# A change to a kernel

A Trainium2 kernel in raw Bass. Each change is traced through the code before it is run; then its result is given, and at the end why.

## The inputs

From the reference program:

~~~python
D_MODEL = 1024
BATCH = 1
SEQ = 512
DEPTH = 2
MLA_HEADS = 8
MLA_NOPE = 64
MLA_ROPE = 32
MLA_V = 64
Q_LORA = 256
KV_LORA = 256
DIFF_HEADS = 4
DIFF_D = 64
D_FF = 4 * D_MODEL
MLA_WIDTH = MLA_HEADS * MLA_V
DIFF_WIDTH = DIFF_HEADS * 2 * DIFF_D
D_MIX = MLA_WIDTH + DIFF_WIDTH
OFF_CQ = 0
OFF_CKV = OFF_CQ + Q_LORA
OFF_KR = OFF_CKV + KV_LORA
OFF_DQ = OFF_KR + MLA_ROPE
OFF_DK = OFF_DQ + DIFF_HEADS * 2 * DIFF_D
OFF_DV = OFF_DK + DIFF_HEADS * 2 * DIFF_D
P_IN = OFF_DV + DIFF_HEADS * 2 * DIFF_D
Q_BLOCK = 128
ROPE_THETA = 10000.0
EPS = 1e-6
SUBLN_EPS = 1e-5
kernel_name = "hybrid_mla_diffattn_alibi_encoder"
_drawn_inputs = setup_inputs
def setup_inputs(seed: int = 0) -> dict:
    key = jax.random.key(seed)
    ks = jax.random.split(key, 18)
    f32 = jnp.float32
    L = DEPTH
    def w(k, shape, fan_in):
        return jax.random.normal(k, shape, f32) * (fan_in ** -0.5)
    def gain(k, shape):
        return 1.0 + 0.01 * jax.random.normal(k, shape, f32)
    return {
        "x": jax.random.normal(ks[0], (BATCH, SEQ, D_MODEL), f32),
        "w_in": w(ks[1], (L, D_MODEL, P_IN), D_MODEL),
        "g_mix": gain(ks[2], (L, D_MODEL)),
        "g_q": gain(ks[3], (L, Q_LORA)),
        "g_kv": gain(ks[4], (L, KV_LORA)),
        "w_uq": w(ks[5], (L, Q_LORA, MLA_HEADS * (MLA_NOPE + MLA_ROPE)), Q_LORA),
        "w_ukv": w(ks[6], (L, KV_LORA, MLA_HEADS * (MLA_NOPE + MLA_V)), KV_LORA),
        "lam_q1": 0.1 * jax.random.normal(ks[7], (L, DIFF_D), f32),
        "lam_k1": 0.1 * jax.random.normal(ks[8], (L, DIFF_D), f32),
        "lam_q2": 0.1 * jax.random.normal(ks[9], (L, DIFF_D), f32),
        "lam_k2": 0.1 * jax.random.normal(ks[10], (L, DIFF_D), f32),
        "g_sub": gain(ks[11], (L, 2 * DIFF_D)),
        "w_out": w(ks[12], (L, D_MIX, D_MODEL), D_MIX),
        "g_mlp": gain(ks[13], (L, D_MODEL)),
        "w_up": w(ks[14], (L, D_MODEL, D_FF), D_MODEL),
        "w_down": w(ks[15], (L, D_FF, D_MODEL), D_FF),
        "g_final": gain(ks[16], (D_MODEL,)),
    }
def setup_inputs(seed=0):
    import zlib
    import numpy as np
    out = dict(_drawn_inputs(seed))
    spreads = {}
    factors = {'g_mix': 5.301,
     'g_q': 8.0,
     'g_kv': 8.0,
     'lam_q2': 4.606,
     'g_sub': 26.975,
     'g_mlp': 5.051,
     'g_final': 32.244}
    for name, (base, spread) in spreads.items():
        noise = np.random.default_rng([zlib.crc32(name.encode()), seed]).standard_normal(out[name].shape)
        drawn = base * np.exp(spread * noise) if base else spread * noise
        out[name] = __import__('jax').numpy.asarray(drawn.astype(out[name].dtype))
    for name, factor in factors.items():
        out[name] = (out[name] * factor).astype(out[name].dtype)
    return out
~~~

## The kernel

This version passes the check below. Parts that the changes do not touch are left out, as marked.

~~~python
import math
from contextlib import ExitStack
import concourse.bass as bass
from concourse import mybir
F32 = mybir.dt.float32
F32R = mybir.dt.float32r
ALU = mybir.AluOpType
ACT = mybir.ActivationFunctionType
AX_X = mybir.AxisListType.X
P = 128
SEQ, D_MODEL, DEPTH = 512, 1024, 2
KD = D_MODEL // P
TT = SEQ // P
MLA_HEADS, NOPE, ROPE, MLA_V = 8, 64, 32, 64
LORA = 256
KC = LORA // P
DIFF_HEADS, DIFF_D = 4, 64
D_FF = 4 * D_MODEL
QK = NOPE + ROPE
DIFF_W = DIFF_HEADS * 2 * DIFF_D
OFF_CQ, OFF_CKV, OFF_KR = 0, LORA, 2 * LORA
OFF_DQ = OFF_KR + ROPE
OFF_DK = OFF_DQ + DIFF_W
OFF_DV = OFF_DK + DIFF_W
P_IN = OFF_DV + DIFF_W
EPS, SUBLN_EPS = 1e-6, 1e-5
ROPE_THETA = 10000.0
FC = 4
CHUNKS = D_FF // (FC * P)
BLK = 1024
NEGD = SEQ + (TT - 1) * P
C_TABQ, C_TABK, C_NEGD = 0, SEQ, 2 * SEQ
C_SIGN = C_NEGD + NEGD
C_INIT = C_SIGN + DEPTH
C_GSC = C_INIT + DEPTH
C_W = C_GSC + DEPTH
G_MIX, G_MLP = 0, DEPTH * KD
G_FINAL = 2 * DEPTH * KD
G_Q = G_FINAL + KD
G_KV = G_Q + DEPTH * KC
G_SUB = G_KV + DEPTH * KC
G_ROWS = G_SUB + DEPTH
SLOPES = [2.0 ** (-8.0 * (h + 1) / DIFF_HEADS) for h in range(DIFF_HEADS)]
DSTEPS = DIFF_HEADS * TT
MSTEPS = MLA_HEADS * TT
STEPS = DSTEPS + MSTEPS
LATENT_USES = ["cq0", "cq1", "ckv0", "ckv1", "kr"]
HEAD_USES = [f"{d}{g}" for g in range(DIFF_HEADS) for d in ("dk", "dq")]
FIRST_USES = HEAD_USES[:3]
def fillers():
    fill = {n: [] for n in range(STEPS)}
    fill[0].append(("dq1", range(0, KD)))
    for g in range(2, DIFF_HEADS):
        n = TT * (g - 2) + 1
        for use in (f"dk{g}", f"dq{g}"):
            fill[n].append((use, range(0, KD // 2)))
            fill[n + 1].append((use, range(KD // 2, KD)))
            n += 2
    for tt in range(TT):
        fill[DSTEPS - 7 + tt].append((f"v{tt}", range(KC)))
    fill[DSTEPS - 3] += [("kp0", range(KC)), ("q0", range(KC))]
    fill[DSTEPS - 2] += [("q1", range(KC))]
    for hd in range(MLA_HEADS - 2):
        n = DSTEPS + 1 + TT * hd
        if hd % 2 == 0:
            fill[n + 2].append((f"kp{hd // 2 + 1}", range(KC)))
        fill[n].append((f"q{hd + 2}", range(KC)))
    for j, (a, b) in enumerate(OUTD_STEPS):
        fill[a].append((f"outd{j}", range(0, 2)))
        fill[b].append((f"outd{j}", range(2, TT)))
    return fill
OUTD_STEPS = [(23, 24), (27, 28), (31, 32), (35, 36), (39, 40), (41, 42), (43, 44), (45, 46)]
FILL = fillers()
def ended(n):
    if n not in FILL:
        return []
    return [u for u, part in FILL[n] if part[-1] == {"o": TT, "d": KD}.get(u[0], KC) - 1]
FILL_USES = [u for n in range(STEPS) for u in ended(n)]
LAST_Q = f"q{MLA_HEADS - 1}"
HALVES = list(range(KD // 2, KD)) + list(range(KD // 2))
OUTM_USES = [f"outm{j}" for j in HALVES]
def mlp_order():
    order = [("up", 0)]
    for c in range(CHUNKS):
        if c + 1 < CHUNKS:
            order.append(("up", c + 1))
        order.append(("down", c))
    return order
MLP_USES = [f"{kind}{c}_{i}" for kind, c in mlp_order() for i in range(FC if kind == "up" else KD)]
EARLY_USES = LATENT_USES + FIRST_USES + FILL_USES
USES = EARLY_USES + OUTM_USES + MLP_USES
USE = {u: k for k, u in enumerate(USES)}
BANK = {}
for names, banks in ((EARLY_USES, (0, 1)), (OUTM_USES + MLP_USES, (0, 1, 2, 3))):
    for k, u in enumerate(names):
        BANK[u] = banks[k % len(banks)]
NTH = {}
BANK_USES = [0] * 4
# ... lines 99 to 101 left out
MISC = ["mix_c", "mix_b", "q_c", "q_b", "kv_c", "kv_b"]
# ... lines 103 to 105 left out
MISC_AT = {m: k for k, m in enumerate(MISC)}
BLOCKS = [(u, 0) for u in LATENT_USES] + [("dv", b) for b in range(TT)] + [(u, 0) for u in HEAD_USES]
# ... lines 108 to 111 left out
BLOCK_AT = {b: k for k, b in enumerate(BLOCKS)}
NBLK = len(BLOCKS)
STAGES = 2
RING = 4
SLOTS = RING + 1
OUTD_AT, OUTM_AT = BLOCK_AT[("outd", 0)], BLOCK_AT[("outm", 2)]
SLOT = [b % RING if b < OUTD_AT else
# ... lines 119 to 121 left out
STAGE = [b % STAGES for b in range(NBLK)]
assert (NBLK - OUTM_AT) % RING == 0
assert SLOT[BLOCK_AT[("ukv", 0)]] == RING - 1
def previous(b, slots=SLOT):
    before = [a for a in range(b) if slots[a] == slots[b]]
    if before:
        return before[-1]
    return max(a for a in range(NBLK) if slots[a] == slots[b]) - NBLK
CHAIN = 3 + DSTEPS
def trunk(nc, x, w_in, g_mix, g_q, g_kv, w_uq, w_ukv, lam_q1, lam_k1, lam_q2, lam_k2,
          g_sub, w_out, g_mlp, w_up, w_down, g_final, cst, out):
    at_byte = [16512]
    def place(name, shape, dt, at=None):
        size = 4 * int(math.prod(shape[1:]))
        if at is None:
            at = at_byte[0]
            at_byte[0] += -(-size // 32) * 32
        return nc.alloc_sbuf_tensor_at(name, shape, dt, offset=at)
# ... lines 140 to 151 left out
    q_hi = place("q_hi", [P, 2, SEQ], F32R, region + 16 * kb)
    q_lo = place("q_lo", [P, 2, SEQ], F32R, region + 20 * kb)
# ... lines 154 to 173 left out
    tmp_y = place("tmp_y", [P, 2, SEQ], F32)
# ... lines 175 to 193 left out
    tabq = consts[:, C_TABQ:C_TABQ + SEQ]
    tabk = consts[:, C_TABK:C_TABK + SEQ]
    sign = consts[0:4, C_SIGN:C_SIGN + DEPTH]
    with ExitStack() as ctx:
        bank = [ctx.enter_context(nc.psum_tensor(f"bank{b}", [P, SEQ], F32)) for b in range(8)]
        MISC_BANK, SC_BANKS, TR_BANKS, DV_BANKS = bank[5], bank[2:5], bank[6:8], [bank[2], bank[3], bank[6], bank[7]]
        per_layer, counters = {}, []
        def counter(name, per):
            sem = ctx.enter_context(nc.semaphore(name))
            per_layer[id(sem)] = per
            counters.append(sem)
            return sem
        def once(name):
            return ctx.enter_context(nc.semaphore(name))
        stage_full = [once(f"stage_full{s}") for s in range(STAGES)]
        w_hi_made, w_lo_made = counter("w_hi_made", NBLK), counter("w_lo_made", NBLK)
        proj_done = counter("proj_done", len(USES))
# ... lines 211 to 213 left out
        sq_ready, ss_acc = counter("sq_ready", 2 * KD + 2 * KC), counter("ss_acc", 2 * KD + 2 * KC)
# ... lines 215 to 218 left out
        d_hi_made, d_lo_made = counter("d_hi_made", 2 * DIFF_HEADS), counter("d_lo_made", 2 * DIFF_HEADS)
        dv_done, dv_hi_made, dv_lo_made = (counter(n, TT) for n in ("dv_done", "dv_hi_made", "dv_lo_made"))
        v_hi_made, k_hi_made = counter("v_hi_made", TT), counter("k_hi_made", MLA_HEADS)
        qf_ready, q_hi_made, q_lo_made = (counter(n, MLA_HEADS) for n in ("qf_ready", "q_hi_made", "q_lo_made"))
# ... lines 223 to 228 left out
        o_hi_made, o_lo_made = counter("o_hi_made", KD), counter("o_lo_made", KD)
# ... lines 230 to 235 left out
        def val(sem, l, k):
            return (l + 1) * per_layer[id(sem)] + k
        def freed(use):
            return bank_free[BANK[use]]
        def read_out(l, use):
            return freed(use), val(freed(use), l, NTH[use] + 1)
        def taken(l, use):
            return freed(use), val(freed(use), l, NTH[use])
        def stream_ready(l, j):
            return read_out(l - 1, f"down{CHUNKS - 1}_{j}")
# ... lines 246 to 261 left out
        def staged(l, b):
            s = STAGE[b]
            return stage_full[s], (l * STAGE.count(s) + STAGE[:b].count(s) + 1) * 16
        def o_tile(n):
            if n < DIFF_HEADS:
                return dq_hi[:, n, :], dq_lo[:, n, :]
            return u_hi[:, n - DIFF_HEADS, :], u_low(n - DIFF_HEADS)
        def e_slot(t):
            return e_t[:, t, :] if t < 4 else e_x[:, t - 4, :]
        def u_low(k):
            return u_lo[:, (k + KD // 2) % KD, :]
        def layers(eng):
            return range(DEPTH)
        def cols(tile, base, l, per=1):
            return tile[:, bass.ds(l * per + base, 1)]
# ... lines 277 to 348 left out
            def power(l, m, k, dst):
                pool.wait_ge(misc_free, val(misc_free, l, m + 1))
                nc.gpsimd.tensor_tensor(dst[:, :], rc[:, :], mhalf[:, :], ALU.pow).then_inc(pow_done, 1)
# ... lines 352 to 360 left out
        def _(act):
# ... lines 362 to 371 left out
            def split(l, b):
                s, r = SLOT[b], STAGE[b]
                act.wait_ge(*staged(l, b))
                act.wait_ge(*block_used(l, previous(b)))
                hi, st, parts = block_parts(b)
                for d, f, n in parts:
                    last = nc.scalar.activation(hi(w_hi, s)[:, :, d:d + n], st(r)[:, :, f:f + n], ACT.Copy)
                last.then_inc(w_hi_made, 1)
            def square(l, n, src):
                act.wait_ge(ss_acc, val(ss_acc, l, n - 1))
                nc.scalar.activation(tmp_s[:, n % 2, :], src, ACT.Square).then_inc(sq_ready, 1)
            def exp_diff(l, e, i):
                act.wait_ge(sc_free, val(sc_free, l, e + 1))
                t = e % 6
                nc.scalar.activation(e_slot(t), e_slot(t), ACT.Exp, scale=-1.0, bias=nmx[:, t:t + 1],
                                     accum_out=rsum[:, t:t + 1]).then_inc(e_ready, 1)
            def t1(l, i):
                act.wait_ge(coef_ready, val(coef_ready, l, i + 1))
                t = 2 * (i % 3) + 1
                nc.scalar.activation(e_slot(t), e_slot(t), ACT.Copy, scale=coefs[:, t:t + 1]).then_inc(t1_ready, 1)
            def normalise(l, i):
                act.wait_ge(coef_ready, val(coef_ready, l, DSTEPS + i + 1))
                nc.scalar.activation(e_t[:, i % 4, :], e_t[:, i % 4, :], ACT.Copy, scale=coefs[:, i % 4:i % 4 + 1]
                                     ).then_inc(p_ready, 1)
            def exp_mla(l, i):
                act.wait_ge(mx_ready, val(mx_ready, l, i + 1))
                act.wait_ge(tr_done, val(tr_done, l, DSTEPS + i - 3))
                if i < 4:
                    act.wait_ge(tr_done, val(tr_done, l, DSTEPS))
                e = 2 * DSTEPS + i
                nc.scalar.activation(e_t[:, i % 4, :], SC_BANKS[e % 3][:, :], ACT.Exp, bias=nmx[:, i % 4:i % 4 + 1],
                                     accum_out=rsum[:, i % 4:i % 4 + 1]).then_inc(sc_free, 1)
            def hi_pt(l, n):
                act.wait_ge(tr_done, val(tr_done, l, n + 1))
                if n % TT == 0:
                    g = n // TT
                    act.wait_ge(misc_done, val(misc_done, l, MISC_AT[f"pv{g - 1}"] + 1 if g else 0))
                q = n % TT
                nc.scalar.activation(pt_hi[:, :, q * P:(q + 1) * P], TR_BANKS[n % 2].rearrange("p (k c) -> p k c", k=TT),
                                     ACT.Copy).then_inc(pt_hi_made, 1)
            def gen(l, use):
                if use[0] == "d":
                    i = HEAD_USES.index(use)
                    act.wait_ge(*read_out(l, use))
                    nc.scalar.activation((dq_hi if i % 2 else dk_hi)[:, i // 2, :], tmp_y[:, i % 2, :], ACT.Copy
                                         ).then_inc(d_hi_made, 1)
                    split(l, BLOCK_AT[(use, 0)] + RING)
                elif use[0] == "v":
                    tt = int(use[1:])
                    act.wait_ge(proj_done, val(proj_done, l, USE[use] + 1))
                    nc.scalar.activation(v_pack[:, tt, :, 0, :], bank[BANK[use]].rearrange("p (h c) -> p h c", h=MLA_HEADS),
                                         ACT.Copy).then_inc(v_hi_made, 1)
                elif use[0] == "k":
                    j = int(use[2:])
                    act.wait_ge(proj_done, val(proj_done, l, USE[use] + 1))
                    act.wait_ge(sc_done, val(sc_done, l, 2 * DSTEPS + max(0, TT * (2 * j - 2))))
                    if j == 1:
                        act.wait_ge(misc_done, val(misc_done, l, MISC_AT[f"pv{DIFF_HEADS - 1}"] + 1))
                    for p in range(2):
                        nc.scalar.activation(k_pack[0:NOPE, 2 * (j % 2) + p, 0, :],
                                             bank[BANK[use]][p * NOPE:(p + 1) * NOPE, :], ACT.Copy
                                             ).then_inc(k_hi_made, 1)
                elif use[0] == "q":
                    hd = int(use[1:])
                    act.wait_ge(qf_ready, val(qf_ready, l, hd + 1))
                    act.wait_ge(sc_done, val(sc_done, l, 2 * DSTEPS + max(0, TT * (hd - 1))))
                    nc.scalar.activation(q_hi[0:QK, hd % 2, :], tmp_y[0:QK, 0, :], ACT.Copy).then_inc(q_hi_made, 1)
            def pv_out(l, g):
                act.wait_ge(misc_done, val(misc_done, l, MISC_AT[f"pv{g}"] + 1))
                if g < DIFF_HEADS:
                    act.wait_ge(o_lo_made, val(o_lo_made, l, g))
                    nc.scalar.activation(tmp_s[:, 0, :], MISC_BANK[:, :], ACT.Copy)
                    nc.scalar.activation(tmp_s[:, 1, :], MISC_BANK[:, :], ACT.Square).then_inc(misc_free, 1)
                else:
                    act.wait_ge(misc_free, val(misc_free, l, MISC_AT[f"pv{g}"]))
                    nc.scalar.activation(tmp_s[0:MLA_V, 1, :], MISC_BANK[MLA_V:P, :], ACT.Copy).then_inc(o_half, 1)
            def o_split(l, n, t):
                if n < DIFF_HEADS:
                    act.wait_ge(misc_free, val(misc_free, l, MISC_AT[f"sub{n}_b"] + 1))
                else:
                    act.wait_ge(misc_free, val(misc_free, l, MISC_AT[f"pv{2 * n - DIFF_HEADS + 1}"] + 1))
                nc.scalar.activation(t[0], tmp_s[:, 0, :], ACT.Copy).then_inc(o_hi_made, 1)
# ... lines 454 to 456 left out
            for l in layers(act):
# ... lines 458 to 464 left out
                for k, use in enumerate(LATENT_USES):
# ... lines 466 to 470 left out
                    else:
                        act.wait_ge(*read_out(l, use))
                        square(l, KD + k, e_t[:, k, :])
                for b in range(TT):
# ... lines 475 to 519 left out
                for k, j in enumerate(HALVES):
                    if k % 2:
                        split(l, OUTM_AT + k // 2 + RING)
                    act.wait_ge(*read_out(l, f"outm{j}"))
                    square(l, KD + 2 * KC + k, h[:, j, :])
                    if k < KD // 2:
# ... lines 526 to 533 left out
                for kind, c in mlp_order():
                    for i in range(FC):
# ... lines 536 to 540 left out
                        if kind == "up":
                            act.wait_ge(hid_f, val(hid_f, l, f + 1))
                            if i == 0:
                                if c >= 2:
                                    act.wait_ge(proj_done, val(proj_done, l, USE[f"down{c - 2}_{KD - 1}"] + 1))
                            nc.scalar.activation(hid_hi[:, c % 2, i, :], tmp_y[:, 1, :], ACT.Copy).then_inc(hid_hi_made, 1)
                            f += 1
            for j in range(KD):
# ... lines 549 to 551 left out
        def _(dve):
            chain = [0]
            def link(l, ins):
                chain[0] += 1
                ins.then_inc(chain_done, 1)
                dve.wait_ge(chain_done, val(chain_done, l, chain[0]))
            def split(l, b):
                s, r = SLOT[b], STAGE[b]
                dve.wait_ge(w_hi_made, val(w_hi_made, l, b + 1))
                if BLOCKS[b][0] == "kr":
                    dve.wait_ge(*block_used(l, previous(b)))
                hi, st, parts = block_parts(b)
                for d, f, n in parts:
                    dst = (hi(w_hi, s)[:, :, 2 * ROPE + d:2 * ROPE + d + n] if BLOCKS[b][0] == "kr"
                           else hi(w_lo, s)[:, :, d:d + n])
                    last = nc.vector.tensor_tensor(dst, st(r)[:, :, f:f + n],
                                                   hi(w_hi, s)[:, :, d:d + n].bitcast(F32), ALU.subtract)
                last.then_inc(w_lo_made, 1)
            def add_square(l, n, first):
                dve.wait_ge(sq_ready, val(sq_ready, l, n + 1))
                if first:
                    nc.vector.tensor_copy(ss[:, :], tmp_s[:, n % 2, :]).then_inc(ss_acc, 1)
                else:
                    dve.wait_ge(ss_acc, val(ss_acc, l, n))
                    nc.vector.tensor_tensor(ss[:, :], ss[:, :], tmp_s[:, n % 2, :], ALU.add).then_inc(ss_acc, 1)
            def stat_col(l, m, count, eps):
                dve.wait_ge(misc_done, val(misc_done, l, m + 1))
                nc.vector.tensor_scalar(rc[:, :], MISC_BANK[:, 0:TT], 1.0 / count, eps, ALU.mult, ALU.add
                                        ).then_inc(misc_free, 1)
            def stat_diag(l, k, src):
                dve.wait_ge(pow_done, val(pow_done, l, k + 1))
                for tt in range(TT):
                    last = nc.vector.tensor_scalar(diag[:, tt, :], ident[:, :], src[:, tt:tt + 1], None, ALU.mult)
                last.then_inc(diag_ready, 1)
            def stat_row(l, m, dst):
                dve.wait_ge(misc_done, val(misc_done, l, m + 1))
                nc.vector.tensor_copy(dst, MISC_BANK[:, :]).then_inc(misc_free, 1)
                dve.wait_ge(misc_free, val(misc_free, l, m + 1))
            def ttr(l, e):
                i, m = divmod(e, 2)
                hd, qt = divmod(i, TT)
                dve.wait_ge(sc_done, val(sc_done, l, e + 1))
                dve.wait_ge(tr_done, val(tr_done, l, i - 2 if i >= 3 else 0))
                off = C_NEGD + (TT - 1 - qt) * P
                nc.vector.tensor_tensor_reduce(e_slot(e % 6), SC_BANKS[e % 3][:, :], consts[:, off:off + SEQ],
                                               -SLOPES[hd], 3.0e38, ALU.add, ALU.min, nmx[:, e % 6:e % 6 + 1]
                                               ).then_inc(sc_free, 1)
            def coef(l, i):
                t = 2 * (i % 3)
                dve.wait_ge(e_ready, val(e_ready, l, 2 * i + 2))
                link(l, nc.vector.reciprocal(coefs[:, t:t + 2], rsum[:, t:t + 2]))
                nc.vector.tensor_scalar(coefs[:, t + 1:t + 2], coefs[:, t + 1:t + 2], cols(lam_b, 0, l), None, ALU.mult
                                        ).then_inc(coef_ready, 1)
            def weights(l, i):
                t = 2 * (i % 3)
                dve.wait_ge(t1_ready, val(t1_ready, l, i + 1))
                nc.vector.scalar_tensor_tensor(out=e_slot(t), in0=e_slot(t), scalar=coefs[:, t:t + 1],
                                               in1=e_slot(t + 1), op0=ALU.mult, op1=ALU.subtract
                                               ).then_inc(w_ready, 1)
            def row_max(l, i):
                e = 2 * DSTEPS + i
                dve.wait_ge(sc_done, val(sc_done, l, e + 1))
                nc.vector.tensor_reduce(nmx[:, i % 4:i % 4 + 1], SC_BANKS[e % 3][:, :], AX_X, ALU.max, negate=True
                                        ).then_inc(mx_ready, 1)
            def inverse_sum(l, i):
                dve.wait_ge(sc_free, val(sc_free, l, 2 * DSTEPS + i + 1))
                nc.vector.reciprocal(coefs[:, i % 4:i % 4 + 1], rsum[:, i % 4:i % 4 + 1]).then_inc(coef_ready, 1)
            def lo_pt(l, n):
                q = n % TT
                dve.wait_ge(pt_hi_made, val(pt_hi_made, l, n + 1))
                piece = lambda t: t[:, :, q * P:(q + 1) * P]
                nc.vector.tensor_tensor(piece(pt_lo), TR_BANKS[n % 2].rearrange("p (k c) -> p k c", k=TT),
                                        piece(pt_hi).bitcast(F32), ALU.subtract).then_inc(pt_lo_made, 1)
            def gen(l, use):
                b = bank[BANK[use]]
                dve.wait_ge(proj_done, val(proj_done, l, USE[use] + 1))
                if use[0] == "d":
                    i = HEAD_USES.index(use)
                    if i % 2 == 0:
                        nc.vector.tensor_tensor(tmp_y[:, 0, :], b[:, :], rb[:, :], ALU.mult).then_inc(freed(use), 1)
                    else:
                        c = DIFF_D ** -0.5 / SLOPES[i // 2]
                        nc.vector.scalar_tensor_tensor(out=tmp_y[:, 1, :], in0=b[:, :], scalar=c, in1=rb[:, :],
                                                       op0=ALU.mult, op1=ALU.mult).then_inc(freed(use), 1)
                    dst, hi = (dq_lo, dq_hi) if i % 2 else (dk_lo, dk_hi)
                    dve.wait_ge(d_hi_made, val(d_hi_made, l, i + 1))
                    nc.vector.tensor_tensor(dst[:, i // 2, :], tmp_y[:, i % 2, :], hi[:, i // 2, :].bitcast(F32),
                                            ALU.subtract).then_inc(d_lo_made, 1)
                    split(l, BLOCK_AT[(use, 0)] + RING)
                elif use[0] == "o":
                    j = int(use[4:])
                    dve.wait_ge(sq_ready, val(sq_ready, l, j + 1))
                    nc.vector.tensor_tensor(h[:, j, :], h[:, j, :], b[:, :], ALU.add).then_inc(freed(use), 1)
                elif use[0] == "v":
                    tt = int(use[1:])
                    dve.wait_ge(v_hi_made, val(v_hi_made, l, tt + 1))
                    nc.vector.tensor_tensor(v_pack[:, tt, :, 1, :], b.rearrange("p (h c) -> p h c", h=MLA_HEADS),
                                            v_pack[:, tt, :, 0, :].bitcast(F32), ALU.subtract).then_inc(freed(use), 1)
                elif use[0] == "k":
                    j = int(use[2:])
                    for p in range(2):
                        dve.wait_ge(k_hi_made, val(k_hi_made, l, 2 * j + p + 1))
                        s = 2 * (j % 2) + p
                        last = nc.vector.tensor_tensor(k_pack[0:NOPE, s, 1, :], b[p * NOPE:(p + 1) * NOPE, :],
                                                       k_pack[0:NOPE, s, 0, :].bitcast(F32), ALU.subtract)
                    last.then_inc(freed(use), 1)
                else:
                    hd = int(use[1:])
                    nc.vector.tensor_tensor(tmp_y[0:QK, 0, :], b[0:QK, :], tabq[0:QK, :], ALU.mult)
                    nc.vector.tensor_tensor(tmp_y[NOPE:QK, 1, :], b[QK:P, :], tabq[QK:P, :], ALU.mult
                                            ).then_inc(freed(use), 1)
                    dve.wait_ge(*read_out(l, use))
                    nc.vector.tensor_tensor(tmp_y[NOPE:QK, 0, :], tmp_y[NOPE:QK, 0, :], tmp_y[NOPE:QK, 1, :], ALU.add
                                            ).then_inc(qf_ready, 1)
            def gen_q_low(l, hd):
                dve.wait_ge(q_hi_made, val(q_hi_made, l, hd + 1))
                nc.vector.tensor_tensor(q_lo[0:QK, hd % 2, :], tmp_y[0:QK, 0, :], q_hi[0:QK, hd % 2, :].bitcast(F32),
                                        ALU.subtract).then_inc(q_lo_made, 1)
            def o_low(l, n, t):
                dve.wait_ge(o_hi_made, val(o_hi_made, l, n + 1))
                nc.vector.tensor_tensor(t[1], tmp_s[:, 0, :], t[0].bitcast(F32), ALU.subtract
                                        ).then_inc(o_lo_made, 1)
            def pv_out(l, g):
                hd = g - DIFF_HEADS
                p = (hd % 2) * MLA_V
                dve.wait_ge(o_half, val(o_half, l, hd + 1))
                nc.vector.tensor_tensor(tmp_s[p:p + MLA_V, 0, :], MISC_BANK[0:MLA_V, :], tmp_s[0:MLA_V, 1, :], ALU.add
                                        ).then_inc(misc_free, 1)
            def stream_low(l, k, j):
                dve.wait_ge(u_hi_made, val(u_hi_made, l, KD + k + 1))
                nc.vector.scalar_tensor_tensor(out=u_low(j), in0=h[:, j, :], scalar=cols(g_cols, G_MLP + j, l, KD),
                                               in1=u_hi[:, j, :].bitcast(F32), op0=ALU.mult, op1=ALU.subtract
                                               ).then_inc(u_lo_made, 1)
            for j in range(KD):
                dve.wait_ge(xt_done, j + 1)
                nc.vector.tensor_copy(h[:, j, :], bank[j % 4][:, :]).then_inc(bank_free[j % 4], 1)
                if j == 0:
                    dve.wait_ge(gt_done, 1)
                    nc.vector.tensor_copy(g_cols[:, :], bank[6][:, 0:G_ROWS]).then_inc(gt_copied, 1)
            dve.wait_ge(g_in, 160)
            nc.vector.tensor_tensor_reduce(lam_r[:, 0, :], lam_r[:, 0, :], lam_r[:, 1, :], 1.0, 0.0, ALU.mult, ALU.add,
# ... lines 693 to 696 left out
            dve.wait_ge(lam_e, 2)
            nc.vector.tensor_scalar(lam_s[:, 2:2 + DEPTH], sign, lam_s[:, 1:2], None, ALU.mult).then_inc(lam_m, 1)
            dve.wait_ge(lam_m, 2)
            nc.vector.tensor_tensor(lam_b[:, :], bank[7][:, 0:DEPTH], consts[:, C_INIT:C_INIT + DEPTH], ALU.add
# ... lines 701 to 704 left out
            for l in layers(dve):
# ... lines 706 to 715 left out
                for k, use in enumerate(LATENT_USES):
                    b = bank[BANK[use]]
                    dve.wait_ge(proj_done, val(proj_done, l, USE[use] + 1))
                    if use != "kr":
                        nc.vector.tensor_tensor(e_t[:, k, :], b[:, :], rb[:, :], ALU.mult).then_inc(freed(use), 1)
                        if use == "cq1":
                            add_square(l, KD, True)
                            add_square(l, KD + 1, False)
                    else:
                        link(l, nc.vector.tensor_tensor(ck[0:2 * ROPE, :], tabk[0:2 * ROPE, :], rb[0:2 * ROPE, :], ALU.mult))
                        dve.wait_ge(kr_half, val(kr_half, l, 1))
                        nc.vector.tensor_tensor(krf[0:2 * ROPE, :], b[0:2 * ROPE, :], krf[0:2 * ROPE, :], ALU.add
                                                ).then_inc(freed(use), 1)
                        dve.wait_ge(*read_out(l, use))
                        link(l, nc.vector.tensor_tensor(krf[0:2 * ROPE, :], krf[0:2 * ROPE, :], ck[0:2 * ROPE, :], ALU.mult))
                        link(l, nc.vector.tensor_copy(ck[0:ROPE, :], krf[ROPE:2 * ROPE, :]))
# ... lines 732 to 739 left out
                for b in range(TT):
                    if b == 0:
                        stat_row(l, MISC_AT["q_b"], rb_c[:, :])
                        for t in range(KC):
                            nc.vector.scalar_tensor_tensor(out=e_t[:, t, :], in0=e_t[:, t, :],
                                                           scalar=cols(g_cols, G_Q + t, l, KC), in1=rb_c[:, :],
                                                           op0=ALU.mult, op1=ALU.mult).then_inc(c_ready, 1)
                    if b == 1:
                        stat_col(l, MISC_AT["kv_c"], LORA, EPS)
                        stat_diag(l, 2, rs)
                    if b == 2:
                        stat_row(l, MISC_AT["kv_b"], rb_c[:, :])
                        for t in range(KC, 2 * KC):
                            nc.vector.scalar_tensor_tensor(out=e_t[:, t, :], in0=e_t[:, t, :],
                                                           scalar=cols(g_cols, G_KV + t - KC, l, KC), in1=rb_c[:, :],
                                                           op0=ALU.mult, op1=ALU.mult).then_inc(c_ready, 1)
                    split(l, BLOCK_AT[("dv", b)] + RING)
                    if b in (1, 2):
                        for t in (0, 1) if b == 1 else (2, 3):
                            dve.wait_ge(c_hi_made, val(c_hi_made, l, t + 1))
                            nc.vector.tensor_tensor(c_lo[:, t, :], e_t[:, t, :], c_hi[:, t, :].bitcast(F32), ALU.subtract
                                                    ).then_inc(c_lo_made, 1)
                for tt in range(TT):
                    dve.wait_ge(dv_hi_made, val(dv_hi_made, l, tt + 1))
                    nc.vector.scalar_tensor_tensor(out=dv_lo[:, tt, :], in0=DV_BANKS[tt][:, :], scalar=rs_mix[:, tt:tt + 1],
                                                   in1=dv_hi[:, tt, :].bitcast(F32), op0=ALU.mult, op1=ALU.subtract
                                                   ).then_inc(dv_lo_made, 1)
                for use in FIRST_USES:
                    gen(l, use)
                for n in range(STEPS + 5):
                    if 0 < n <= DSTEPS:
                        coef(l, n - 1)
                    if n < DSTEPS:
                        ttr(l, 2 * n)
                        ttr(l, 2 * n + 1)
                    elif n == DSTEPS:
                        weights(l, n - 1)
                        row_max(l, 0)
                    elif n <= STEPS:
# ... lines 779 to 781 left out
                    g, r = divmod(n - 8, TT)
                    if r == 0 and 0 <= g < DIFF_HEADS:
                        stat_col(l, MISC_AT[f"sub{g}_c"], 2 * DIFF_D, SUBLN_EPS)
                    if r == 0 and DIFF_HEADS <= g < DIFF_HEADS + MLA_HEADS - 1:
                        pv_out(l, g)
                    if 0 < n < DSTEPS:
                        weights(l, n - 1)
                    if 3 <= n < STEPS + 3:
                        lo_pt(l, n - 3)
                    if n in (DSTEPS - 2, DSTEPS + 3):
                        for p in (0, 1) if n == DSTEPS - 2 else (2, 3):
                            dve.wait_ge(krb_hi_made, val(krb_hi_made, l, p + 1))
                            nc.vector.tensor_tensor(k_pack[NOPE:QK, p, 1, :], krf[NOPE:QK, :],
                                                    k_pack[NOPE:QK, p, 0, :].bitcast(F32), ALU.subtract
                                                    ).then_inc(krb_lo_made, 1)
                    for use in ended(n - 1):
                        gen(l, use)
                        if use[0] == "q":
                            gen_q_low(l, int(use[1:]))
                    if r == 0 and 0 <= g < DIFF_HEADS:
                        stat_diag(l, 3 + g, rs)
                    if r == 2 and 0 <= g < DIFF_HEADS:
                        dve.wait_ge(misc_done, val(misc_done, l, MISC_AT[f"sub{g}_b"] + 1))
                        nc.vector.scalar_tensor_tensor(out=tmp_s[:, 0, :], in0=tmp_s[:, 0, :], scalar=cols(gsl, 0, l),
                                                       in1=MISC_BANK[:, :], op0=ALU.mult, op1=ALU.mult
                                                       ).then_inc(misc_free, 1)
                        o_low(l, g, o_tile(g))
                    if r == 1 and g >= DIFF_HEADS and (g - DIFF_HEADS) % 2 == 1 and g < DIFF_HEADS + MLA_HEADS - 1:
                        hd = g - DIFF_HEADS
                        o_low(l, DIFF_HEADS + hd // 2, o_tile(DIFF_HEADS + hd // 2))
                    if n in OUT_SPLITS:
                        split(l, OUT_SPLITS[n])
                pv_out(l, DIFF_HEADS + MLA_HEADS - 1)
                o_low(l, KD - 1, o_tile(KD - 1))
                for k, j in enumerate(HALVES):
                    use = f"outm{j}"
                    dve.wait_ge(proj_done, val(proj_done, l, USE[use] + 1))
                    nc.vector.tensor_tensor(h[:, j, :], h[:, j, :], bank[BANK[use]][:, :], ALU.add).then_inc(freed(use), 1)
                    if k % 2:
                        split(l, OUTM_AT + k // 2 + RING)
                    add_square(l, KD + 2 * KC + k, k == 0)
                    if k < KD // 2:
                        dve.wait_ge(*read_out(l, use))
                        stream_low(l, k, j)
                for k, j in list(enumerate(HALVES))[KD // 2:]:
# ... lines 827 to 832 left out
                for kind, c in mlp_order():
                    for i in range(FC):
                        if kind == "up":
                            use = f"up{c}_{i}"
                            dve.wait_ge(proj_done, val(proj_done, l, USE[use] + 1))
                            nc.vector.tensor_tensor(tmp_y[:, 0, :], bank[BANK[use]][:, :], rb[:, :], ALU.mult
                                                    ).then_inc(freed(use), 1)
                            dve.wait_ge(*read_out(l, use))
                            nc.vector.scalar_tensor_tensor(out=tmp_y[:, 1, :], in0=tmp_y[:, 0, :], scalar=0.0,
                                                           in1=tmp_y[:, 0, :], op0=ALU.max, op1=ALU.mult
                                                           ).then_inc(hid_f, 1)
                            f += 1
                        else:
                            for j in (2 * i, 2 * i + 1):
                                use = f"down{c}_{j}"
                                dve.wait_ge(proj_done, val(proj_done, l, USE[use] + 1))
                                nc.vector.tensor_tensor(h[:, j, :], h[:, j, :], bank[BANK[use]][:, :], ALU.add
                                                        ).then_inc(freed(use), 1)
                        if b + RING < NBLK:
                            split(l, b + RING)
# ... lines 853 to 855 left out
                        if kind == "up":
                            dve.wait_ge(hid_hi_made, val(hid_hi_made, l, f))
                            nc.vector.tensor_tensor(hid_lo[:, c % 2, i, :], tmp_y[:, 1, :], hid_hi[:, c % 2, i, :].bitcast(F32),
                                                    ALU.subtract).then_inc(hid_lo_made, 1)
                assert chain[0] == CHAIN, chain[0]
            for j in range(KD):
# ... lines 862 to 865 left out
            for j in range(KD):
                if j >= 2:
                    dve.wait_ge(yt_done, j - 1)
                nc.vector.scalar_tensor_tensor(out=tmp_y[:, j % 2, :], in0=h[:, j, :],
                                               scalar=g_cols[:, G_FINAL + j:G_FINAL + j + 1],
                                               in1=rb[:, :], op0=ALU.mult, op1=ALU.mult).then_inc(y_ready, 1)
                if j:
                    dve.wait_ge(yt_done, j)
# ... lines 874 to 879 left out
        def _(pe):
            def three(acc, terms, first, last):
                for t, ((a_hi, a_lo), (b_hi, b_lo)) in enumerate(terms):
                    for m, (a, b) in enumerate(((a_hi, b_hi), (a_hi, b_lo), (a_lo, b_hi))):
                        mm = nc.tensor.matmul(acc, a, b, start=first and t == 0 and m == 0,
                                              stop=last and t == len(terms) - 1 and m == 2)
                return mm
            def wtile(s, k, w=P):
                return w_hi[:, s, k * w:(k + 1) * w], w_lo[:, s, k * w:(k + 1) * w]
            def u(k):
                return u_hi[:, k, :], u_low(k)
            def stat_c(l, m, src=None):
                pe.wait_ge(misc_free, val(misc_free, l, m))
                for tt in range(TT):
                    mm = nc.tensor.matmul(MISC_BANK[:, tt:tt + 1], (ss[:, tt * P:(tt + 1) * P] if src is None
                                                                   else src[:, tt * P:(tt + 1) * P]),
                                          ones[:, 0:1], start=True, stop=True)
                mm.then_inc(misc_done, 1)
            def stat_b(l, m, k):
                pe.wait_ge(diag_ready, val(diag_ready, l, k + 1))
                pe.wait_ge(misc_free, val(misc_free, l, m))
                nc.tensor.matmul(MISC_BANK[:, :], ones[:, :], diag.rearrange("p t c -> p (t c)"), start=True, stop=True
                                 ).then_inc(misc_done, 1)
            def scores(l, n):
                if n < DSTEPS:
                    hd, qt = divmod(n, TT)
                    if qt == 0:
                        pe.wait_ge(d_lo_made, val(d_lo_made, l, 2 * hd + 2))
                    for m in range(2):
                        e = 2 * n + m
# ... lines 910 to 914 left out
                else:
                    hd, qt = divmod(n - DSTEPS, TT)
                    e = 2 * DSTEPS + n - DSTEPS
                    if qt == 0:
                        pe.wait_ge(q_lo_made, val(q_lo_made, l, hd + 1))
                        pe.wait_ge(krb_lo_made, val(krb_lo_made, l, 2 if hd < 2 else 4))
                        pe.wait_ge(*read_out(l, f"kp{hd // 2}"))
                    pe.wait_ge(sc_free, val(sc_free, l, e - 2))
                    b = hd % 2
                    three(SC_BANKS[e % 3][:, :],
                          [((q_hi[0:QK, b, qt * P:(qt + 1) * P], q_lo[0:QK, b, qt * P:(qt + 1) * P]),
                            (k_pack[0:QK, hd % 4, 0, :], k_pack[0:QK, hd % 4, 1, :]))], True, True).then_inc(sc_done, 1)
            def turn(l, n):
                t = 2 * (n % 3) if n < DSTEPS else (n - DSTEPS) % 4
                if n < DSTEPS:
                    pe.wait_ge(w_ready, val(w_ready, l, n + 1))
                else:
                    pe.wait_ge(p_ready, val(p_ready, l, n - DSTEPS + 1))
                pe.wait_ge(pt_lo_made, val(pt_lo_made, l, n - 1))
                for kt in range(TT):
                    mm = nc.tensor.transpose(TR_BANKS[n % 2][:, kt * P:(kt + 1) * P], e_slot(t)[:, kt * P:(kt + 1) * P],
                                             ident[:, :])
                mm.then_inc(tr_done, 1)
            def values(l, g):
# ... lines 939 to 947 left out
                if hd == 0:
                    for tt in range(TT):
                        pe.wait_ge(*read_out(l, f"v{tt}"))
                for kt in range(TT):
                    for pt in (pt_hi, pt_lo):
# ... lines 953 to 955 left out
            def block_ready(l, b):
                return (w_hi_made, val(w_hi_made, l, b + 1)), (w_lo_made, val(w_lo_made, l, b + 1))
            def head_sum(l, use, part):
                high, low = block_ready(l, BLOCK_AT[(use, 0)])
                pe.wait_ge(*high)
                pe.wait_ge(*low)
                pe.wait_ge(*taken(l, use))
                for t in part:
                    mm = three(bank[BANK[use]][:, :], [(wtile(SLOT[BLOCK_AT[(use, 0)]], t), u(t))], t == 0, t == KD - 1)
                if part[-1] == KD - 1:
                    mm.then_inc(proj_done, 1)
            def out_sum(l, use, part):
# ... lines 968 to 973 left out
                for t in part:
                    n = t if name == "outd" else DIFF_HEADS + t
                    pe.wait_ge(o_lo_made, val(o_lo_made, l, n + 1))
                    w = tuple(x[:, s, t * 256 + (j % 2) * P:t * 256 + (j % 2 + 1) * P] for x in (w_hi, w_lo))
                    mm = three(bank[BANK[use]][:, :], [(w, o_tile(n))], t == 0, t == TT - 1)
# ... lines 979 to 1002 left out
            pe.wait_ge(g_in, 160)
            nc.tensor.transpose(bank[6][:, 0:G_ROWS], g_rows[0:G_ROWS, :], ident[0:G_ROWS, 0:G_ROWS]).then_inc(gt_done, 1)
            for j in range(KD):
                pe.wait_ge(x_in, 32)
# ... lines 1007 to 1146 left out
OUT_SPLITS = dict(zip((19, 30, 37, 39, 41, 43, 45, 48), range(OUTD_AT, OUTM_AT + TT)))
_INS = ["x", "w_in", "g_mix", "g_q", "g_kv", "w_uq", "w_ukv", "lam_q1", "lam_k1", "lam_q2", "lam_k2",
# ... lines 1149 to 1169 left out
def kernel(**inputs):
# ... lines 1171 to 1175 left out
    for name in _INS:
        a = np.ascontiguousarray(inputs[name])
        arrays[f"in_{name}"] = a
        args.append(nc.dram_tensor(f"in_{name}", a.shape, mybir.dt.from_np(a.dtype), kind="ExternalInput").ap())
    c = shape_constants(np)
    arrays["in_cst"] = c
    args.append(nc.dram_tensor("in_cst", c.shape, F32, kind="ExternalInput").ap())
    args.append(nc.dram_tensor("out_0", (1, SEQ, D_MODEL), F32, kind="ExternalOutput").ap())
# ... lines 1184 to 1187 left out
~~~

## The check

Each version is built for the chip and then run in the instruction-level simulator with its race detector on. The run must end, and the outputs must be finite and agree with the reference within bounds. A version can fail by a data race, a semaphore race, a deadlock, NaN or inf, wrong values, a read of memory that it has not written, or a refusal by the build. The simulator fills memory that was never written with NaN and refuses most reads of bytes that still belong to an earlier tile.

## Change 1, to the kernel above

~~~diff
--- before.py
+++ after.py
@@ -46,18 +46,17 @@
 STEPS = DSTEPS + MSTEPS
 LATENT_USES = ["cq0", "cq1", "ckv0", "ckv1", "kr"]
 HEAD_USES = [f"{d}{g}" for g in range(DIFF_HEADS) for d in ("dk", "dq")]
-FIRST_USES = HEAD_USES[:3]
+FIRST_USES = HEAD_USES[:4]
 def fillers():
     fill = {n: [] for n in range(STEPS)}
-    fill[0].append(("dq1", range(0, KD)))
     for g in range(2, DIFF_HEADS):
-        n = TT * (g - 2) + 1
+        n = TT * (g - 2)
         for use in (f"dk{g}", f"dq{g}"):
             fill[n].append((use, range(0, KD // 2)))
             fill[n + 1].append((use, range(KD // 2, KD)))
             n += 2
     for tt in range(TT):
-        fill[DSTEPS - 7 + tt].append((f"v{tt}", range(KC)))
+        fill[DSTEPS - 8 + tt].append((f"v{tt}", range(KC)))
     fill[DSTEPS - 3] += [("kp0", range(KC)), ("q0", range(KC))]
     fill[DSTEPS - 2] += [("q1", range(KC))]
     for hd in range(MLA_HEADS - 2):
@@ -627,21 +626,35 @@
                 dve.wait_ge(proj_done, val(proj_done, l, USE[use] + 1))
                 if use[0] == "d":
                     i = HEAD_USES.index(use)
+                    dve.wait_ge(d_lo_made, val(d_lo_made, l, max(0, i - 1)))
                     if i % 2 == 0:
                         nc.vector.tensor_tensor(tmp_y[:, 0, :], b[:, :], rb[:, :], ALU.mult).then_inc(freed(use), 1)
                     else:
                         c = DIFF_D ** -0.5 / SLOPES[i // 2]
                         nc.vector.scalar_tensor_tensor(out=tmp_y[:, 1, :], in0=b[:, :], scalar=c, in1=rb[:, :],
                                                        op0=ALU.mult, op1=ALU.mult).then_inc(freed(use), 1)
+                elif use[0] == "o":
+                    j = int(use[4:])
+                    dve.wait_ge(sq_ready, val(sq_ready, l, j + 1))
+                    nc.vector.tensor_tensor(h[:, j, :], h[:, j, :], b[:, :], ALU.add).then_inc(freed(use), 1)
+                elif use[0] == "q":
+                    dve.wait_ge(d_lo_made, val(d_lo_made, l, 2 * DIFF_HEADS))
+                    dve.wait_ge(q_lo_made, val(q_lo_made, l, int(use[1:])))
+                    nc.vector.tensor_tensor(tmp_y[0:QK, 0, :], b[0:QK, :], tabq[0:QK, :], ALU.mult)
+                    nc.vector.tensor_tensor(tmp_y[NOPE:QK, 1, :], b[QK:P, :], tabq[QK:P, :], ALU.mult
+                                            ).then_inc(freed(use), 1)
+                    dve.wait_ge(*read_out(l, use))
+                    nc.vector.tensor_tensor(tmp_y[NOPE:QK, 0, :], tmp_y[NOPE:QK, 0, :], tmp_y[NOPE:QK, 1, :], ALU.add
+                                            ).then_inc(qf_ready, 1)
+            def gen_low(l, use):
+                b = bank[BANK[use]]
+                if use[0] == "d":
+                    i = HEAD_USES.index(use)
                     dst, hi = (dq_lo, dq_hi) if i % 2 else (dk_lo, dk_hi)
                     dve.wait_ge(d_hi_made, val(d_hi_made, l, i + 1))
                     nc.vector.tensor_tensor(dst[:, i // 2, :], tmp_y[:, i % 2, :], hi[:, i // 2, :].bitcast(F32),
                                             ALU.subtract).then_inc(d_lo_made, 1)
                     split(l, BLOCK_AT[(use, 0)] + RING)
-                elif use[0] == "o":
-                    j = int(use[4:])
-                    dve.wait_ge(sq_ready, val(sq_ready, l, j + 1))
-                    nc.vector.tensor_tensor(h[:, j, :], h[:, j, :], b[:, :], ALU.add).then_inc(freed(use), 1)
                 elif use[0] == "v":
                     tt = int(use[1:])
                     dve.wait_ge(v_hi_made, val(v_hi_made, l, tt + 1))
@@ -655,18 +668,11 @@
                         last = nc.vector.tensor_tensor(k_pack[0:NOPE, s, 1, :], b[p * NOPE:(p + 1) * NOPE, :],
                                                        k_pack[0:NOPE, s, 0, :].bitcast(F32), ALU.subtract)
                     last.then_inc(freed(use), 1)
-                else:
+                elif use[0] == "q":
                     hd = int(use[1:])
-                    nc.vector.tensor_tensor(tmp_y[0:QK, 0, :], b[0:QK, :], tabq[0:QK, :], ALU.mult)
-                    nc.vector.tensor_tensor(tmp_y[NOPE:QK, 1, :], b[QK:P, :], tabq[QK:P, :], ALU.mult
-                                            ).then_inc(freed(use), 1)
-                    dve.wait_ge(*read_out(l, use))
-                    nc.vector.tensor_tensor(tmp_y[NOPE:QK, 0, :], tmp_y[NOPE:QK, 0, :], tmp_y[NOPE:QK, 1, :], ALU.add
-                                            ).then_inc(qf_ready, 1)
-            def gen_q_low(l, hd):
-                dve.wait_ge(q_hi_made, val(q_hi_made, l, hd + 1))
-                nc.vector.tensor_tensor(q_lo[0:QK, hd % 2, :], tmp_y[0:QK, 0, :], q_hi[0:QK, hd % 2, :].bitcast(F32),
-                                        ALU.subtract).then_inc(q_lo_made, 1)
+                    dve.wait_ge(q_hi_made, val(q_hi_made, l, hd + 1))
+                    nc.vector.tensor_tensor(q_lo[0:QK, hd % 2, :], tmp_y[0:QK, 0, :], q_hi[0:QK, hd % 2, :].bitcast(F32),
+                                            ALU.subtract).then_inc(q_lo_made, 1)
             def o_low(l, n, t):
                 dve.wait_ge(o_hi_made, val(o_hi_made, l, n + 1))
                 nc.vector.tensor_tensor(t[1], tmp_s[:, 0, :], t[0].bitcast(F32), ALU.subtract
@@ -675,6 +681,7 @@
                 hd = g - DIFF_HEADS
                 p = (hd % 2) * MLA_V
                 dve.wait_ge(o_half, val(o_half, l, hd + 1))
+                dve.wait_ge(o_lo_made, val(o_lo_made, l, DIFF_HEADS + hd // 2))
                 nc.vector.tensor_tensor(tmp_s[p:p + MLA_V, 0, :], MISC_BANK[0:MLA_V, :], tmp_s[0:MLA_V, 1, :], ALU.add
                                         ).then_inc(misc_free, 1)
             def stream_low(l, k, j):
@@ -766,6 +773,7 @@
                                                    ).then_inc(dv_lo_made, 1)
                 for use in FIRST_USES:
                     gen(l, use)
+                    gen_low(l, use)
                 for n in range(STEPS + 5):
                     if 0 < n <= DSTEPS:
                         coef(l, n - 1)
@@ -788,16 +796,16 @@
                         weights(l, n - 1)
                     if 3 <= n < STEPS + 3:
                         lo_pt(l, n - 3)
-                    if n in (DSTEPS - 2, DSTEPS + 3):
-                        for p in (0, 1) if n == DSTEPS - 2 else (2, 3):
+                    for use in ended(n - 2):
+                        gen_low(l, use)
+                    if n in (DSTEPS - 1, DSTEPS + 4):
+                        for p in (0, 1) if n == DSTEPS - 1 else (2, 3):
                             dve.wait_ge(krb_hi_made, val(krb_hi_made, l, p + 1))
                             nc.vector.tensor_tensor(k_pack[NOPE:QK, p, 1, :], krf[NOPE:QK, :],
                                                     k_pack[NOPE:QK, p, 0, :].bitcast(F32), ALU.subtract
                                                     ).then_inc(krb_lo_made, 1)
                     for use in ended(n - 1):
                         gen(l, use)
-                        if use[0] == "q":
-                            gen_q_low(l, int(use[1:]))
                     if r == 0 and 0 <= g < DIFF_HEADS:
                         stat_diag(l, 3 + g, rs)
                     if r == 2 and 0 <= g < DIFF_HEADS:
@@ -805,12 +813,13 @@
                         nc.vector.scalar_tensor_tensor(out=tmp_s[:, 0, :], in0=tmp_s[:, 0, :], scalar=cols(gsl, 0, l),
                                                        in1=MISC_BANK[:, :], op0=ALU.mult, op1=ALU.mult
                                                        ).then_inc(misc_free, 1)
+                    if r == 3 and 0 <= g < DIFF_HEADS:
                         o_low(l, g, o_tile(g))
                     if r == 1 and g >= DIFF_HEADS and (g - DIFF_HEADS) % 2 == 1 and g < DIFF_HEADS + MLA_HEADS - 1:
                         hd = g - DIFF_HEADS
                         o_low(l, DIFF_HEADS + hd // 2, o_tile(DIFF_HEADS + hd // 2))
-                    if n in OUT_SPLITS:
-                        split(l, OUT_SPLITS[n])
+                    if n - 1 in OUT_SPLITS:
+                        split(l, OUT_SPLITS[n - 1])
                 pv_out(l, DIFF_HEADS + MLA_HEADS - 1)
                 o_low(l, KD - 1, o_tile(KD - 1))
                 for k, j in enumerate(HALVES):
~~~

### Trace

**Step 1. The diff, hunk by hunk.**
- `FIRST_USES` grows to four, so dq1 leaves `fill[0]`. The `dk2..dq3` and `v` fillers move one step earlier (PSUM banks 0 and 1).
- DVE `gen` loses its low halves. It gains waits on `d_lo_made` and `q_lo_made`.
- New `gen_low` holds the low halves for d, v, kp and q, and the ring `split`. It takes over `gen_q_low`.
- `pv_out` gains a wait on `o_lo_made`.
- In the step loop, `gen_low` runs for `ended(n - 2)`, the krb subtraction moves to n = 15 and 20, `o_low` moves to r == 3, and `OUT_SPLITS` runs one step later.

**Step 2. Fill table.** DSTEPS = 16 and STEPS = 48. dk2 ends at 1, dq2 at 3, dk3 at 5, dq3 at 7, and v0..v3 at 8..11. kp0 and q0 stay at 13, q1 at 14, q2 at 17, kp1 at 19, q3 at 21, q4 at 25, kp2 at 27, q5 at 29, q6 at 33, kp3 at 35, q7 at 37. The order in `EARLY_USES` is unchanged: 5 latent, 8 head, v0..v3 at positions 13 to 16, kp0 at 17, q0 at 18, q1 at 19. With two alternating banks, v0, v2, kp0 and q1 take bank 1; v1, v3 and q0 take bank 0.

**Step 3. tmp_y under the split gen.** Could a later `gen` overwrite tmp_y before its low half is read? For d, `d_lo_made >= max(0, i - 1)`: i = 2 needs 1 (dk0 low), and i = 7 needs 6 (dq2 low, same column 1). The low half itself waits on `d_hi_made`, so the ACT read is covered too. For q0, all 8 d lows are required; dq3's runs at n = 9 and q0's `gen` at n = 14. For q1 at n = 15, `q_lo_made >= 1` is met by `gen_low(q0)`, earlier in that same iteration. No overwrite is possible.

**Step 4. PSUM reads in gen_low.** v and kp are now read one iteration after the `proj_done` wait in `gen`. The bank is freed only by `.then_inc(freed(use), 1)` in `gen_low`, and PE's `head_sum` waits `taken`. The data therefore survives, but the bank is held until DVE iteration end + 2 instead of end + 1. PE's fillers must tolerate that.

**Step 5. Bank waits, v first.** v2 at PE step 10 needs v0, freed at DVE n = 10. v3 at 11 needs v1, freed at 11. kp0 at 13 needs v2, freed at 12. q0 at 13 needs v3, freed at 13. Each asks DVE for an iteration no later than the PE step. DVE iteration n contains `ttr(l, 2 * n)`, which waits `sc_done >= 2n + 1`, so these work when PE issues `scores(n)` before the fillers of step n. The earlier kernel already had q1 at 14 needing kp0 freed at DVE 14.

**Step 6. q1 after kp0.** Both use bank 1, at steps 13 and 14. kp0's bank is now freed by `last.then_inc(freed(use), 1)` inside `gen_low`, called for `ended(n - 2)`, so n = 15. Before reaching it, DVE 15 runs `ttr(l, 30)` and `ttr(l, 31)`. These wait `sc_done >= 31` and then 32, which are `scores(15)` on PE. Is `scores(15)` ahead of the step 14 filler on the PE queue? If PE does `scores(n)` then `FILL[n]`, it is behind: PE sits on `taken(q1)`, waiting for kp0's bank; DVE sits on `sc_done` 31, waiting for `scores(15)`. That closes a cycle. The Trainium skill's TensorE page lets only LDWEIGHTS be pulled ahead, with matmuls in program order, so the hardware does not break it. The PE step loop lies in omitted lines 1007 to 1146, and `taken`'s use for q1 lies in omitted code as well; `head_sum` shows the pattern. A look-ahead of one score step would dissolve the cycle, since three score banks leave some room for it.

**Step 7. Does any printed line favour either order?** The table indexes fillers by the score step, and the v fillers were shifted one step, exactly what v3 to q0 needs under same-step order (12 to 13 would also have been a gap of one). No printed PE line shows `scores(n + 1)` issued before `FILL[n]`. The kp0 to q1 pair is the only two-iteration release left with a gap of one.

**Step 8. Other kp releases.** kp1 at 19 (bank 1) precedes outd0, which starts at 23. kp2 at 27 precedes q5 at 29, on bank 1; freed at DVE 29, gap two. kp3 at 35 precedes q7 at 37, on bank 0; also two. These hold.

**Step 9. Scores operands.** `scores(16)` needs `q_lo_made` 1, krb 2 and kp0's release: all at DVE 15, which asks only for `scores(15)`. hd 2 at step 24 needs krb 4, produced at n = 20. q2's low at n = 19 overwrites q_lo slot 0 behind `q_hi_made`, which ACT issues after `sc_done >= 36`, covering hd 0's four scores.

**Step 10. o_low and pv_out.** `o_low(g)` runs at n = 11 + 4g, the last d at 23. ACT `pv_out` waits `o_lo_made >= g` before rewriting tmp_s slot 0. DVE `pv_out` at n = 24 requires 4, already met; hd 2 at n = 32 requires 5, met at 29; the tail requires 7, met at n = 45. outd0's second half at step 24 needs 4 as well.

**Step 11. Output splits.** Keys 19..48 now act at 20..49, inside range 53. Block 1 is split at DVE 31 while outd2 starts at PE 31: a gap of zero, allowed when scores come first. DVE `split` still waits `w_hi_made`.

**Step 12. Weighing.** Data ordering is well fenced by the added waits. The unclosed place is kp0's bank, released only after DVE has consumed `scores(15)`, while q1's filler at step 14 wants it. Under the natural PE order this stops every run in layer 0; only an unseen look-ahead saves it. The forecast is a deadlock, with moderate certainty because the PE loop is not printed.

Verdict before the run: it deadlocks (chance of passing: 40 in 100).

### Result

The version passed the check.

## Why change 1 passed

A near version failed with a data race:

~~~text
RaceCondition: Single-core race (core 0)
WRITE(tmp_y_79) without proper synchronization with prior op READ(tmp_y_79) which is DVE instruction #261, but this WRITE is only synchronized with DVE instructions through #260.
Prior Instruction I-3195 : DVE TensorTensor wait:S[q_hi_made]>=9 out=[dt.float32r@q_lo_60_set:[[1024, 96], [1, 512]]] in=[dt.float32@tmp_y_79_set:[[1024, 96], [1, 512]], dt.float32@q_hi_59_set:[[1024, 96], [1, 512]]] op=AluOpType.subtract  update:S[q_lo_made]++1
[cut]
~~~

From that version to this one:

~~~diff
--- before.py
+++ after.py
@@ -627,4 +627,5 @@
                 if use[0] == "d":
                     i = HEAD_USES.index(use)
+                    dve.wait_ge(d_lo_made, val(d_lo_made, l, max(0, i - 1)))
                     if i % 2 == 0:
                         nc.vector.tensor_tensor(tmp_y[:, 0, :], b[:, :], rb[:, :], ALU.mult).then_inc(freed(use), 1)
@@ -638,4 +639,6 @@
                     nc.vector.tensor_tensor(h[:, j, :], h[:, j, :], b[:, :], ALU.add).then_inc(freed(use), 1)
                 elif use[0] == "q":
+                    dve.wait_ge(d_lo_made, val(d_lo_made, l, 2 * DIFF_HEADS))
+                    dve.wait_ge(q_lo_made, val(q_lo_made, l, int(use[1:])))
                     nc.vector.tensor_tensor(tmp_y[0:QK, 0, :], b[0:QK, :], tabq[0:QK, :], ALU.mult)
                     nc.vector.tensor_tensor(tmp_y[NOPE:QK, 1, :], b[QK:P, :], tabq[QK:P, :], ALU.mult
@@ -679,4 +682,5 @@
                 p = (hd % 2) * MLA_V
                 dve.wait_ge(o_half, val(o_half, l, hd + 1))
+                dve.wait_ge(o_lo_made, val(o_lo_made, l, DIFF_HEADS + hd // 2))
                 nc.vector.tensor_tensor(tmp_s[p:p + MLA_V, 0, :], MISC_BANK[0:MLA_V, :], tmp_s[0:MLA_V, 1, :], ALU.add
                                         ).then_inc(misc_free, 1)
~~~

The riskiest place is column 0 of `tmp_y`. The change moves q's low half to `for use in ended(n - 2): gen_low(l, use)`, while `gen` still runs for `ended(n - 1)`. At n = 15, q0's low subtraction therefore comes before q1's `gen`, with only the two krb subtractions between them, and that `gen` overwrites `tmp_y[0:QK, 0, :]`. The added `dve.wait_ge(q_lo_made, val(q_lo_made, l, int(use[1:])))` closes this: for q1 in layer 0 it asks for 9, which only the completed q0 subtraction supplies.

The near version lacked that line. Its message names the reader: `wait:S[q_hi_made]>=9` is layer 0, head 0, with output `q_lo`. The unnamed write is likely q1's first multiply. "Through #260" fits kp0's last subtraction: kp0's and q1's uses share a bank, so q1's `proj_done` follows that release, but not the next instruction, #261.

The passing kernel had `gen_q_low` at n = 14 and q1 at n = 15, with `coef`'s `link` between; its `chain_done` wait likely supplied the order there.

The rule, that an overwrite needs synchronization with an earlier DVE read, comes from the message. The `d_lo_made` waits ask for the low subtractions of the d halves in the same way; removing those alone was not run.

On a chip. No chip run of this version is shown, and a pass in the simulator leaves that open.

The trace in hindsight. Step 12 went wrong, on a condition that step 6 left open. Step 6 found a real dependency: q1 takes kp0's bank, released at DVE n = 15 after `ttr(l, 30)` and `ttr(l, 31)`. It then showed that a cycle closes if PE issues the step 14 filler before `scores(15)`, which is true as a conditional; step 12 called that the "natural PE order" and made it the forecast. No printed PE line fixes that order. Step 7 treated the absence of a line showing a look-ahead as support, and the shifted fillers are compatible with either order. The run ended, so the cycle does not exist; a look-ahead is the likely reason. Step 6 had itself named a look-ahead that dissolves it, so the printed code supported no deadlock.

Step 3 found the place that matters and closed it correctly: `q_lo_made >= 1` is the relative count, 9 in layer 0. It did not rank this as the riskiest access. The bank and trip numbers of steps 2, 5 and 8 recount correctly.

To carry over. When a low-half read of a shared scratch tile is moved later, next to the following overwrite on the same engine, check that an explicit completion wait replaces the one that used to lie between. A deadlock cycle needs every edge, issue order included, shown by a line.
